# A change to a kernel

A Trainium2 kernel in Tile. Each change is traced through the code before it is run; then its result is given, and at the end why.

## The inputs

From the reference program:

~~~python
D_MODEL = 1024
BATCH = 1
SEQ = 512
DEPTH = 2
CTX_LEN = 256
GRID_W = 64
EPS = 1e-6
ROPE_BASE = 10000.0
Q_BLOCK = 128
f32 = jnp.float32
H_A = 4
DH_A = 64
DV_A = 2 * DH_A
A_W = H_A * DV_A
H_B = 4
DH_B = 128
B_W = H_B * DH_B
GDN_CHUNK = 64
CONV_K = 5
H_C = 8
DH_C = 128
WIN_R = 8
WIN_C = 16
MIX_ODD = H_C * DH_C
MIX_EVEN = A_W + B_W
EVEN_IN = 3 * A_W + 4 * B_W + 4 * H_B
EVEN_CUTS = [A_W, 2 * A_W, 3 * A_W, 3 * A_W + 3 * B_W, 3 * A_W + 4 * B_W]
FF_HIDDEN = ((8 * D_MODEL // 3 + 255) // 256) * 256
N_EVEN = (DEPTH + 1) // 2
N_ODD = DEPTH // 2
kernel_name = "hybrid_diffattn_gdn_natten_trunk"
_drawn_inputs = setup_inputs
def setup_inputs(seed: int = 0) -> dict:
    key = jax.random.key(seed)
    ks = jax.random.split(key, 24)
    d = D_MODEL
    nrm = lambda k, shape, s: jax.random.normal(k, shape, f32) * s
    dt = jnp.exp(jax.random.uniform(ks[17], (N_EVEN, 2, H_B), f32, math.log(1e-3), math.log(1e-1)))
    return {
        "x": nrm(ks[0], (BATCH, SEQ, d), 1.0),
        "c": nrm(ks[1], (BATCH, d), 1.0),
        "ctx": nrm(ks[2], (BATCH, CTX_LEN, d), 1.0),
        "c_ctx": nrm(ks[3], (d,), 1.0),
        "ada_w": nrm(ks[4], (DEPTH, d, 6 * d), 0.5 * d ** -0.5),
        "ada_b": nrm(ks[5], (DEPTH, 6 * d), 0.01),
        "norm_mix": 1.0 + nrm(ks[6], (DEPTH, d), 0.02),
        "norm_ffn": 1.0 + nrm(ks[7], (DEPTH, d), 0.02),
        "ffn_w_in": nrm(ks[8], (DEPTH, d, 2 * FF_HIDDEN), d ** -0.5),
        "ffn_w_out": nrm(ks[9], (DEPTH, FF_HIDDEN, d), FF_HIDDEN ** -0.5),
        "even_w_in": nrm(ks[10], (N_EVEN, d, EVEN_IN), d ** -0.5),
        "even_w_out": nrm(ks[11], (N_EVEN, MIX_EVEN, d), MIX_EVEN ** -0.5),
        "diff_qk_gain": 1.0 + nrm(ks[12], (N_EVEN, 2, DH_A), 0.02),
        "diff_lambda": nrm(ks[13], (N_EVEN, 4, DH_A), 0.1),
        "diff_subln": 1.0 + nrm(ks[14], (N_EVEN, DV_A), 0.02),
        "gdn_conv": nrm(ks[15], (N_EVEN, CONV_K, 3 * B_W), CONV_K ** -0.5),
        "gdn_a_log": jnp.log(jax.random.uniform(ks[16], (N_EVEN, 2, H_B), f32, 1.0, 16.0)),
        "gdn_dt_bias": dt + jnp.log(-jnp.expm1(-dt)),
        "gdn_norm": 1.0 + nrm(ks[18], (N_EVEN, DH_B), 0.02),
        "odd_w_in": nrm(ks[19], (N_ODD, d, 3 * MIX_ODD), d ** -0.5),
        "odd_w_out": nrm(ks[20], (N_ODD, MIX_ODD, d), MIX_ODD ** -0.5),
        "na_qk_gain": 1.0 + nrm(ks[21], (N_ODD, 2, DH_C), 0.02),
        "na_rpb": nrm(ks[22], (N_ODD, H_C, 2 * WIN_R - 1, 2 * WIN_C - 1), 0.02),
    }
def setup_inputs(seed=0):
    import zlib
    import numpy as np
    out = dict(_drawn_inputs(seed))
    spreads = {}
    factors = {'ada_b': 3.51,
     'norm_mix': 8.0,
     'norm_ffn': 6.656,
     'diff_qk_gain': 8.0,
     'diff_lambda': 8.0,
     'diff_subln': 58.067,
     'gdn_norm': 8.0,
     'na_qk_gain': 8.0,
     'na_rpb': 200.0}
    for name, (base, spread) in spreads.items():
        noise = np.random.default_rng([zlib.crc32(name.encode()), seed]).standard_normal(out[name].shape)
        drawn = base * np.exp(spread * noise) if base else spread * noise
        out[name] = __import__('jax').numpy.asarray(drawn.astype(out[name].dtype))
    for name, factor in factors.items():
        out[name] = (out[name] * factor).astype(out[name].dtype)
    return out
~~~

## The kernel

This version passes the check below. Parts that the changes do not touch are left out, as marked.

~~~python
import math
from contextlib import ExitStack
import concourse.bass as bass
import concourse.tile as tile
from concourse import mybir
F32 = mybir.dt.float32
F32R = mybir.dt.float32r
I32 = mybir.dt.int32
AF = mybir.ActivationFunctionType
ALU = mybir.AluOpType
AX = mybir.AxisListType
PSUM = bass.MemoryType.PSUM
D = 1024
NC_TOK = 256
NL_TOK = 512
NT = NC_TOK + NL_TOK
KT = 8
EPS = 1e-6
HID_T = 22
GROUPS = [(0, 6), (6, 5), (11, 6), (17, 5)]
CTX = slice(0, 256)
LAT = slice(256, 768)
# ... lines 23 to 26 left out
def const_layout():
# ... lines 28 to 40 left out
    for b in (16, 32, 64):
        c = np.arange(64)
        colf = 2 * b * (c // b) + c % b
        rp, rb = p // (2 * b), (p // b) % 2
# ... lines 45 to 54 left out
    return np.concatenate(parts, axis=1)
# ... lines 56 to 59 left out
def lab(name):
    LAB[0] = name
    MARK(name)
class Weave:
    SPAN = 30000
    def __init__(self, tc):
        self.tc = tc
        self.base = tc.cur_priority
        self.pc = {}
        self.t = 0.0
        self.s = []
        self.done = set()
    def add(self, gen, prio, name=None, after=(), cls=0):
# ... lines 73 to 97 left out
def build(tc, a, out, dbg=None):
    nc = tc.nc
    V, G, S, T, DMA = nc.vector, nc.gpsimd, nc.scalar, nc.tensor, nc.sync
    es = ExitStack()
    with es:
        cp = es.enter_context(tc.tile_pool(name="cp", bufs=1))
        hp = es.enter_context(tc.tile_pool(name="hp", bufs=1))
        wp = es.enter_context(tc.tile_pool(name="wp", bufs=4))
        def ct(name, shape, dt=F32):
            return cp.tile(shape, dt, name=name, tag=name)
        cst = ct("cst", [128, CONST.shape[1]])
        DMA.dma_start(out=cst, in_=a["cst"])
# ... lines 110 to 112 left out
        ident, ones = cc("ident"), cc("le")[:, 127:128]
# ... lines 114 to 121 left out
            st = wp.tile([128, n], F32, name="st", tag="st", bufs=2)
# ... lines 123 to 125 left out
        def wsplit(src, n):
            st = wstage(src, n)
            hi = wp.tile([128, n], F32R, name="whi", tag="whi", bufs=3)
            lo = wp.tile([128, n], F32R, name="wlo", tag="wlo", bufs=3)
            S.activation(out=hi, in_=st, func=AF.Copy)
            V.tensor_tensor(out=lo, in0=st, in1=hi.bitcast(F32), op=ALU.subtract)
            return hi, lo
        nops = []
        dep = mybir.DependencyInfo(mybir.DependencyClass.Sync, mybir.DependencyReason.DATA)
        def mm3(ps, pairs, pace=0):
            n = 3 * len(pairs)
            c = 0
            for wh, wl, xh, xl in pairs:
                for p, q in ((wh, xh), (wh, xl), (wl, xh)):
                    r = T.matmul(out=ps, lhsT=p, rhs=q, start=(c == 0), stop=(c == n - 1))
                    if pace and c % pace == 0 and len(nops) >= 2:
                        tc.add_manual_dep(r.ins, nops[-2].name, dep, reason="pace")
                    if pace and (c % pace == pace - 1 or c == n - 1):
                        g = G.engine_nop()
                        tc.add_manual_dep(g.ins, r.ins.name, dep, reason="pace")
                        nops.append(g.ins)
                    c += 1
        def rsqrt(pool, v, n, tag="rs"):
            y = pool.tile([128, n], F32, name="rs_y", tag=tag + "y")
            t = pool.tile([128, n], F32, name="rs_t", tag=tag + "t")
            vh = pool.tile([128, n], F32, name="rs_v", tag=tag + "v")
            V.tensor_scalar(out=y.bitcast(I32), in0=v.bitcast(I32), scalar1=1, scalar2=None, op0=ALU.logical_shift_right)
            V.tensor_scalar(out=y.bitcast(I32), in0=y.bitcast(I32), scalar1=-1.0, scalar2=float(0x5F375A86), op0=ALU.mult, op1=ALU.add)
            V.tensor_scalar(out=vh, in0=v, scalar1=-0.5, scalar2=None, op0=ALU.mult)
            for _ in range(3):
                V.tensor_tensor(out=t, in0=y, in1=y, op=ALU.mult)
                V.tensor_tensor(out=t, in0=t, in1=vh, op=ALU.mult)
                V.scalar_tensor_tensor(out=y, in0=t, scalar=1.5, in1=y, op0=ALU.add, op1=ALU.mult)
            return y
        scT = ct("scT", [128, KT, 32])
        V.memset(scT, 0.0)
        S.activation(out=scT[:, :, 0:2], in_=cvec, func=AF.Silu)
        scal = {}
# ... lines 164 to 166 left out
        def ada_gen(l, b, psp, mk, stage=None, gap=1200, kg=KT):
            lab(f"ada{l}{b}")
            sc = ct(f"scal{l}{b}", [128, 2, 16])
            for hf in range(2):
                row = cp.tile([128, 256], F32, name="adrow", tag="adrow")
                for k in range(KT):
                    st = (stage or wstage)(a["ada_w"][l, b, hf, k], 1024)
                    if k % kg == 0:
                        acc = psp.tile([128, 256], F32, name="adacc", tag=mk)
                    for j in range(4):
                        T.matmul(
                            out=acc[32 * j:32 * j + 32, :], lhsT=scT[:, k, :], rhs=st[:, 256 * j:256 * j + 256],
                            start=(k % kg == 0), stop=(k % kg == kg - 1), tile_position=(0, 32 * j),
                        )
                    if k == kg - 1:
                        V.tensor_copy(out=row, in_=acc)
                    elif k % kg == kg - 1:
                        V.tensor_tensor(out=row, in0=acc, in1=row, op=ALU.add)
                    yield 450, gap
                tp = psp.tile([128, 2, 128], F32, name="adtp", tag=mk)
                for q in range(2):
                    T.transpose(out=tp[:, q, :], in_=row[:, q * 128:q * 128 + 128], identity=ident)
                for s in range(2):
                    o = 16 * b + 8 * hf
                    V.tensor_tensor(
                        out=sc[:, s, 8 * hf:8 * hf + 8].rearrange("p (j q) -> p j q", q=2),
                        in0=tp.rearrange("p q (j u) -> p j q u", u=32)[:, :, :, s],
                        in1=ada_b[:, l, o:o + 8].rearrange("p (j q) -> p j q", q=2), op=ALU.add,
                    )
            names = [("sh_m", "sc_m"), ("g_m", "sh_f"), ("sc_f", "g_f")][b]
            for i, nm in enumerate(names):
                for s in range(2):
                    v = sc[:, s, 8 * i:8 * i + 8]
                    if nm.startswith("sc"):
                        w = 0 if nm == "sc_m" else 1
                        t = ct(f"gain{l}{w}{s}", [128, KT])
                        V.scalar_tensor_tensor(out=t, in0=v, scalar=1.0, in1=nrm[:, l, w, :], op0=ALU.add, op1=ALU.mult)
                        scal[l, "a_m" if w == 0 else "a_f", s] = t
                    else:
                        scal[l, nm, s] = v
            yield 500, 0
        def new_h(lat_only=False):
            hi = [hp.tile([128, NT], F32R, name=f"hhi{k}", tag=f"hhi{k}") for k in range(KT)]
            lo = [hp.tile([128, NT], F32R, name=f"hlo{k}", tag=f"hlo{k}") for k in range(KT)]
            return hi, lo
        def norm_mod(x, av, sv, pool, psp, mk, lat_only=False, perm=False):
            lab("norm")
            c0 = 256 if lat_only else 0
            tts = list(range(c0 // 128, 6))
            segs = ([] if lat_only else [(1, CTX)]) + [(0, LAT)]
            ssq = pool.tile([128, NT], F32, name="ssq", tag="ssq", bufs=1)
            for k in range(KT):
                sq = ssq if k == 0 else pool.tile([128, NT], F32, name="sq", tag="sq", bufs=2)
                S.activation(out=sq[:, c0:], in_=x[k][:, c0:], func=AF.Square)
                if k:
                    G.tensor_tensor(out=ssq[:, c0:], in0=ssq[:, c0:], in1=sq[:, c0:], op=ALU.add)
            sp = psp.tile([128, 512], F32, name="sp", tag=mk)
            for tt in tts:
                T.matmul(out=sp[:, tt:tt + 1], lhsT=ssq[:, tt * 128:tt * 128 + 128], rhs=ones, start=True, stop=True)
            ms = pool.tile([128, 6], F32, name="ms", tag="ms", bufs=1)
            t0 = tts[0]
            V.tensor_scalar(out=ms[:, t0:], in0=sp[:, t0:6], scalar1=1.0 / D, scalar2=EPS, op0=ALU.mult, op1=ALU.add)
            r = rsqrt(pool, ms[:, t0:], 6 - t0)
            rb = pool.tile([128, NT], F32, name="rb", tag="rb", bufs=1)
            for _, sl in segs:
                bp = psp.tile([128, 512], F32, name="bp", tag=mk)
                n = sl.stop - sl.start
                for i in range(n // 128):
                    c = sl.start // 128 + i - t0
                    T.matmul(out=bp[:, i * 128:i * 128 + 128], lhsT=r[:, c:c + 1].to_broadcast([128, 128]), rhs=ident, start=True, stop=True)
                S.activation(out=rb[:, sl], in_=bp[:, 0:n], func=AF.Copy)
            hi, lo = new_h()
            for k in range(KT):
                t = pool.tile([128, NT], F32, name="nt", tag="nt", bufs=2)
                for s, sl in segs:
                    o, i0, i1 = t[:, sl], x[k][:, sl], rb[:, sl]
                    if perm and s == 0:
                        o = o.rearrange("p (c r) -> p r c", r=8)
                        i0 = i0.rearrange("p (r c) -> p r c", r=8)
                        i1 = i1.rearrange("p (r c) -> p r c", r=8)
                    V.scalar_tensor_tensor(out=o, in0=i0, scalar=av[s][:, k:k + 1], in1=i1, op0=ALU.mult, op1=ALU.mult)
                    S.activation(out=hi[k][:, sl], in_=t[:, sl], func=AF.Identity, bias=sv[s][:, k:k + 1])
                    V.scalar_tensor_tensor(
                        out=lo[k][:, sl], in0=t[:, sl], scalar=sv[s][:, k:k + 1], in1=hi[k][:, sl].bitcast(F32),
# ... lines 251 to 256 stand in the diff
        dr = es.enter_context(tc.tile_pool(name="dr", bufs=1, space=bass.MemoryType.DRAM))
        kx.mixd = [dr.tile([128, NT], F32, name=f"mixd{i}", tag=f"mixd{i}") for i in range(4)]
        kx.mixa = [dr.tile([128, NT], F32, name=f"mixa{i}", tag=f"mixa{i}") for i in range(4)]
        kx.qkvd = [[dr.tile([128, 772], F32, name=f"qkvd{i}{z}", tag=f"qkvd{i}{z}") for z in range(3)] for i in range(4)]
        kx.x1d = [dr.tile([128, NT], F32, name=f"x1d{c}", tag=f"x1d{c}") for c in range(KT)]
        kx.rawd = [dr.tile([128, 6, 256], F32, name=f"rawd{i}", tag=f"rawd{i}") for i in range(6)]
        kx.sgd = [dr.tile([128, NT], F32, name=f"sgd{i}", tag=f"sgd{i}") for i in range(4)]
        with tc.tile_pool(name="x0", bufs=1) as x0p, tc.tile_pool(name="x0s", bufs=2, space=PSUM) as x0s:
            x = []
            for k in range(KT):
                t = x0p.tile([128, NT], F32, name=f"x0_{k}", tag=f"x0_{k}")
                DMA.dma_start(out=t, in_=a["xT"][:, k, :])
                x.append(t)
            def stage0(src, n):
                st = x0p.tile([128, n], F32, name="st0", tag="st0", bufs=12)
                if src is not None:
                    DMA.dma_start(out=st, in_=src)
                return st
            ada_block(0, 0, x0s, "a", stage=stage0)
            hi, lo = norm_mod(
                x, [scal[0, "a_m", 0], scal[0, "a_m", 1]], [scal[0, "sh_m", 0], scal[0, "sh_m", 1]], x0p, x0s, "n"
            )
        if dbg == "h0":
            for k in range(KT):
                t = cp.tile([128, 512], F32, name="dbg", tag="dbg")
                V.tensor_tensor(out=t, in0=hi[k][:, LAT].bitcast(F32), in1=lo[k][:, LAT].bitcast(F32), op=ALU.add)
                DMA.dma_start(out=out[:, k, :], in_=t)
            return
        x = l0_mixer(kx, hi, lo, es)
        if dbg == "x1":
            for k in range(KT):
                DMA.dma_start(out=out[:, k, :], in_=x[k][:, LAT])
            return
        if dbg == "c1":
            for k in range(KT):
# ... lines 292 to 310 stand in the diff
    tc, nc, a = kx.tc, kx.nc, kx.a
    V, G, S, T, DMA = nc.vector, nc.gpsimd, nc.scalar, nc.tensor, nc.sync
    DR = nc.gpsimd
    cc, ident, ones, wsplit, mm3, rsqrt, scal = kx.cc, kx.ident, kx.ones, kx.wsplit, kx.mm3, kx.rsqrt, kx.scal
    es, es2, es3 = ExitStack(), ExitStack(), ExitStack()
    with es:
        dn = es.enter_context(tc.tile_pool(name="dn", bufs=1))
        dp = es.enter_context(tc.tile_pool(name="dp", bufs=2, space=PSUM))
        mp = es2.enter_context(tc.tile_pool(name="mp", bufs=1))
        ma = es3.enter_context(tc.tile_pool(name="ma", bufs=1, side="right"))
        pp = es2.enter_context(tc.tile_pool(name="pp", bufs=2, space=PSUM))
        pq = es2.enter_context(tc.tile_pool(name="pq", bufs=1, space=PSUM))
        sp = es2.enter_context(tc.tile_pool(name="sp", bufs=1, space=PSUM))
        drp = es.enter_context(tc.tile_pool(name="drp", bufs=1, space=bass.MemoryType.DRAM))
        def mt(name, shape, bufs=1, dt=F32, tag=None):
            return mp.tile(shape, dt, name=name, tag=tag or name, bufs=bufs)
        def at(name, shape, bufs=1, dt=F32, tag=None):
            return ma.tile(shape, dt, name=name, tag=tag or name, bufs=bufs)
        def dps(n):
            return dp.tile([128, n], F32, name="d", tag="d")
        def pps(shape):
            return pp.tile(shape, F32, name="m", tag="m")
        def qps(shape):
            return pq.tile(shape, F32, name="p", tag="p")
        def load(name, shape):
            t = mt(name, shape)
            DMA.dma_start(out=t, in_=a[name])
# ... lines 338 to 367 left out
        def vpair(i):
# ... lines 369 to 371 left out
            for k0, k1 in ((0, 3), (3, 6), (6, 8)) if i == 0 else ((0, 4), (4, 8)):
                wh, wl = wsplit(a[f"w0v{i}"][:, k0 * n:k1 * n], (k1 - k0) * n)
# ... lines 374 to 386 left out
        def fm_unit(src, evict):
            wh, wl = wsplit(src, 1024)
# ... lines 389 to 579 left out
        def b_inv(h, d):
# ... lines 581 to 583 left out
            for b in (16, 32, 64):
                msk = cc(("yf" if d == 0 else "yb") + str(b))
                xsel = X.rearrange("p c (P two b) -> p (c P) two b", two=2, b=b)[:, :, d, :]
                np_ = 64 // b
# ... lines 588 to 614 left out
        def b_scan(h, d):
# ... lines 616 to 649 left out
            for stp, c in enumerate(order):
                u = mt("u", [128, 128], bufs=2)
                up = pps([128, 2, 128])
# ... lines 653 to 659 left out
                if stp < 5:
                    kg = mt("kg", [128, 128], bufs=2)
# ... lines 662 to 704 left out
        def a_dense(h):
            lab(f"Ad{h}")
            ws = [wsplit(a["w0qk"][h, half], 1024) for half in range(2)]
# ... lines 708 to 722 left out
        def a_prep(h, t0, ar):
            lab(f"Ap{h}")
            ss = at("ass", [128, 8])
            sq = scratch()[:, 0:512]
# ... lines 727 to 732 left out
            for z in range(2):
                av = ar[:, :, 128 * z:128 * z + 128].rearrange("p t (m f) -> p t m f", f=64)
                G.tensor_tensor(out=av, in0=av, in1=again[:, z, :].unsqueeze(1).unsqueeze(1).to_broadcast([128, 2, 2, 64]), op=ALU.mult)
            if t0 >= 2:
                xv = ar.rearrange("p t (g f two) -> p t g f two", g=4, two=2)
# ... lines 738 to 750 left out
            def fin():
                keep = LAB[0]
                lab(f"Ap{h}")
                for z in range(2):
                    ps = dps(256).rearrange("p (t i) -> p t i", i=128)
                    av = ar[:, :, 128 * z:128 * z + 128]
# ... lines 757 to 765 left out
        def g_unit(h):
            lab(f"G{h}")
            sg = dn.tile([128, 776], F32, name="cin", tag="cin", bufs=1)[:, 0:NT]
# ... lines 769 to 772 left out
        def sps(shape):
            return sp.tile(shape, F32, name="t", tag="t")
        lab("setupA")
        again = at("again", [128, 2, 64])
        DMA.dma_start(out=again, in_=a["again"])
        dlam = at("dlam", [128, 4, 64], tag="e", bufs=2)
        DMA.dma_start(out=dlam, in_=a["dlam"])
        subl = at("subl", [128, 1])
        DMA.dma_start(out=subl, in_=a["subl"])
# ... lines 782 to 785 left out
        V.tensor_tensor(out=lamt, in0=dl[:, :, 0, :], in1=dl[:, :, 1, :], op=ALU.mult)
        V.tensor_reduce(out=lam2, in_=lamt, op=ALU.add, axis=AX.X)
        S.activation(out=lam2, in_=lam2, func=AF.Exp)
        V.tensor_tensor(out=nlam, in0=lam2[:, 1:2], in1=lam2[:, 0:1], op=ALU.subtract)
        V.tensor_scalar(out=nlam, in0=nlam, scalar1=-LAM_INIT, scalar2=None, op0=ALU.add)
        subs = at("subs", [128, 1])
        V.tensor_scalar(out=subs, in0=subl, scalar1=1.0 - LAM_INIT, scalar2=None, op0=ALU.mult)
        def etile():
            return at("e", [128, NT], bufs=2)
        def a_attn(h):
# ... lines 796 to 809 left out
            def score(u, m):
# ... lines 811 to 816 left out
                ps = sp.tile([128, 1024], F32, name="S", tag="S")
# ... lines 818 to 822 left out
                nm = u.nm[:, m:m + 1]
# ... lines 824 to 835 left out
            def fin(u):
# ... lines 837 to 844 left out
                ov = sps([128, 128])
# ... lines 846 to 893 left out
        hi2, lo2 = {}, {}
        def split(k, m):
            hi2[k] = kx.hp.tile([128, NT], F32R, name=f"hhi{k}", tag=f"hhi{k}")
            lo2[k] = kx.hp.tile([128, NT], F32R, name=f"hlo{k}", tag=f"hlo{k}")
# ... lines 898 to 907 left out
        def out_part(xc, c, wh, wl, wo, kts):
            for s, sl in ((1, CTX), (0, LAT)):
                ps = dps(sl.stop - sl.start)
                mm3(ps, [
                    (wh[:, wo + 128 * i:wo + 128 * i + 128], wl[:, wo + 128 * i:wo + 128 * i + 128], hi2[k][:, sl], lo2[k][:, sl])
                    for i, k in enumerate(kts)
                ])
                V.scalar_tensor_tensor(
                    out=xc[:, sl], in0=ps, scalar=scal[0, "g_m", s][:, c:c + 1], in1=xc[:, sl], op0=ALU.mult, op1=ALU.add,
                )
        def out1():
# ... lines 919 to 924 left out
            for c in range(KT):
                xc = dn.tile([128, 776], F32, name="xc", tag=("cin", "xc")[c % 2])[:, 0:NT]
                DMA.dma_start(out=xc, in_=a["xT"][:, c, :])
                wh, wl = wsplit(a["w0outa"][c], 768)
                out_part(xc, c, wh, wl, 0, range(6))
                DMA.dma_start(out=kx.x1d[c], in_=xc)
# ... lines 931 to 938 left out
        for i, (nm, gen, deps) in enumerate(units):
            w.add(aged(filled(gen, fill.get(nm, 0))), 10 + i, nm, deps, DENSE)
# ... lines 941 to 947 left out
            w.add(b_post(h), 4, f"post{h}", {f"scan{h}0", f"scan{h}1"}, 0)
            deps = {f"Ap{h}"} | ({"vp1"} if h == 2 else set()) | ({f"att{h - 1}"} if h else set())
            w.add(a_attn(h), 5, f"att{h}", deps, 2)
        w.run()
        tc.cur_priority = w.pc[DENSE]
        es3.close()
# ... lines 954 to 972 stand in the diff
def full_ap(t):
    f = t[:]
    return bass.AP(f.tensor, f.offset, [[128, 128], [CS, 6], [1, 128]])
# ... lines 976 to 1000 stand in the diff
                ws = []
                for z in range(2):
                    ada_step()
                    lab(f"ffi{l}{gi}")
# ... lines 1005 to 1059 stand in the diff
                    for k in range(KT)
                ])
                evict(tt, ps)
        def head(h, qraw):
            hp2 = h % 2
            lab(f"L{h}d")
            raw = lp.tile([128, 10, 128], F32, name="raw", tag="raw", bufs=1)
            vt = lp.tile([128, 6, 128], F32, name="vt", tag="vt", bufs=2)
            ws = [wsplit(a["w1kv"][h, half], 1024) for half in range(2)]
            def ev(tt, ps):
                S.activation(out=raw[:, tt, :], in_=ps[:, 0:128], func=AF.Copy)
                S.activation(out=vt[:, tt, :], in_=ps[:, 128:256], func=AF.Copy)
            tm(ws, range(6), ev)
            bin_ = lp.tile([128, 256], F32, name="bin", tag="bin", bufs=2)
            bed = lp.tile([128, 128], F32, name="bed", tag="bed", bufs=2)
            DMA.dma_start(out=bin_, in_=a["rin"][h])
            DMA.dma_start(out=bed, in_=a["red"][h])
            lab(f"L{h}p")
            sq = lp.tile([128, 10, 128], F32, name="sq", tag="sq", bufs=1)
            S.activation(out=sq[:, 0:6, :], in_=raw[:, 0:6, :], func=AF.Square)
            S.activation(out=sq[:, 6:10, :], in_=qraw[:, :, 128 * hp2:128 * hp2 + 128], func=AF.Square)
            ss = lp.tile([128, 10], F32, name="ss", tag="ss", bufs=1)
            V.tensor_reduce(out=ss, in_=sq, op=ALU.add, axis=AX.X)
            V.tensor_scalar(out=ss, in0=ss, scalar1=1.0 / 128.0, scalar2=EPS, op0=ALU.mult, op1=ALU.add)
            r = kx.rsqrt(lp, ss, 10, tag="lr")
            V.tensor_scalar(out=r[:, 6:10], in0=r[:, 6:10], scalar1=128.0 ** -0.5, scalar2=None, op0=ALU.mult)
            G.tensor_tensor(out=raw[:, 0:6, :], in0=raw[:, 0:6, :], in1=r[:, 0:6].unsqueeze(2).to_broadcast([128, 6, 128]), op=ALU.mult)
            G.tensor_tensor(out=raw[:, 6:10, :], in0=qraw[:, :, 128 * hp2:128 * hp2 + 128],
# ... lines 1088 to 1105 stand in the diff
                    T.matmul(out=sc[0:64, 128:384], lhsT=qf[:, 0:64], rhs=kf[:, 0:256], start=True, stop=True)
                    T.matmul(out=sc[64:128, 128:384], lhsT=qf[:, 448:512], rhs=kf[:, 0:256], start=True, stop=True)
                else:
                    q = qf[:, 64 + 128 * qi:192 + 128 * qi]
                    T.matmul(out=sc[:, 0:256], lhsT=q, rhs=kf[:, 256 + 128 * qi:512 + 128 * qi], start=True, stop=True)
                    T.matmul(out=sc[:, 256:512], lhsT=q, rhs=kf[:, 0:256], start=True, stop=True)
                V.tensor_tensor(out=sc[:, 0:nl], in0=sc[:, 0:nl], in1=bed if edge else bin_, op=ALU.add)
                mx = lp.tile([128, 1], F32, name="mx", tag="mx", bufs=2)
                sm = lp.tile([128, 1], F32, name="sm", tag="sm", bufs=2)
                V.tensor_reduce(out=mx, in_=sc[:, 0:n], op=ALU.max, axis=AX.X)
                V.tensor_scalar(out=mx, in0=mx, scalar1=-1.0, scalar2=None, op0=ALU.mult)
                E = lp.tile([128, 512], F32, name="E", tag="E", bufs=2)
# ... lines 1118 to 1130 stand in the diff
                    T.matmul(out=ov[:, 0:64], lhsT=vt[:, 2, :], rhs=PT[:, 0, 0:64], start=False, stop=False)
                    T.matmul(out=ov[:, 64:128], lhsT=vt[:, 5, :], rhs=PT[:, 0, 64:128], start=False, stop=True)
                    segs = [(0, 64, 0), (64, 128, 448)]
                else:
                    for j, (vi, pi) in enumerate(((2 + qi, 0), (3 + qi, 1), (0, 2), (1, 3))):
                        T.matmul(out=ov, lhsT=vt[:, vi, :], rhs=PT[:, pi, :], start=(j == 0), stop=(j == 3))
                    segs = [(0, 128, 64 + 128 * qi)]
                for o0, o1, q0 in segs:
                    w = o1 - o0
                    S.activation(out=mixh[h][:, q0:q0 + w], in_=ov[:, o0:o1], func=AF.Copy)
                    V.tensor_tensor(out=mixl[h][:, q0:q0 + w], in0=ov[:, o0:o1], in1=mixh[h][:, q0:q0 + w].bitcast(F32), op=ALU.subtract)
        qraw = None
        for h in range(8):
            if h % 2 == 0:
                qraw = lp.tile([128, 4, 256], F32, name="qraw", tag="qraw", bufs=2)
                ws = [wsplit(a["w1q"][h // 2, half], 1024) for half in range(2)]
# ... lines 1147 to 1163 stand in the diff
    f = np.ascontiguousarray
    o = {}
    o["cst"] = f(CONST)
    xt = np.concatenate([g["ctx"][0], g["x"][0]], axis=0).T
    o["xT"] = f(xt.reshape(KT, 128, NT).transpose(1, 0, 2))
    cv = np.stack([g["c"][0], g["c_ctx"]], axis=-1)
    o["cT"] = f(cv.reshape(KT, 128, 2).transpose(1, 0, 2))
    o["ada_w"] = f(g["ada_w"].reshape(2, KT, 128, 3, 2, 1024).transpose(0, 3, 4, 1, 2, 5))
    o["ada_b"] = f(g["ada_b"].reshape(2, 48, 128).transpose(2, 0, 1))
    nr = np.stack([g["norm_mix"], g["norm_ffn"]], axis=1)
    o["nrm"] = f(nr.reshape(2, 2, KT, 128).transpose(3, 0, 1, 2))
    def fm(w, cols):
        kt = w.shape[0] // 128
        return w[:, cols].reshape(kt, 128, 128).transpose(1, 0, 2).reshape(128, kt * 128)
    def tmw(w):
        n = w.shape[1]
# ... lines 1180 to 1182 left out
    o["w0v0"] = f(tm8(np.concatenate([w[:, 1024:1280], w[:, 3584:3600]], axis=1)))
    o["w0v1"] = f(tm8(w[:, 1280:1536]))
    o["w0qk"] = f(np.stack([tmw(np.concatenate([w[:, 128 * h:128 * h + 128], w[:, 512 + 128 * h:640 + 128 * h]], axis=1)) for h in range(4)]))
    sl = lambda c: slice(c, c + 128)
    o["w0b"] = f(np.stack([np.stack([fm(w, sl(1536 + 512 * z + 128 * h)) for z in (1, 0, 2)]) for h in range(4)]))
    o["w0g"] = f(np.stack([fm(w, sl(3072 + 128 * h)) for h in range(4)]))
    wo = g["even_w_out"][0]
    rows = [slice(128 * k, 128 * k + 128) for k in (0, 1, 2, 4, 5, 6, 3, 7)]
    wo = np.concatenate([wo[r] for r in rows])
    o["w0outa"] = f(np.stack([fm(wo[:768], sl(128 * c)) for c in range(8)]))
    o["w0outb"] = f(wo[768:].reshape(2, 128, 2, 4, 128).transpose(2, 1, 3, 0, 4).reshape(2, 128, 1024))
    o["wfi"] = f(np.stack([np.stack([np.stack([fm(g["ffn_w_in"][l], sl(2816 * z + 128 * t)) for z in range(2)]) for t in range(22)]) for l in range(2)]))
    for gi, (t0, ng) in enumerate(GROUPS):
        o[f"wfo{gi}"] = f(np.stack([np.stack([fm(g["ffn_w_out"][l][128 * t0:128 * (t0 + ng)], sl(128 * c)) for c in range(8)]) for l in range(2)]))
# ... lines 1197 to 1203 stand in the diff
    o["dtb"] = bc(g["gdn_dt_bias"][0].reshape(8), (8,))
    o["dlam"] = bc(g["diff_lambda"][0], (4, 64))
    o["again"] = bc(g["diff_qk_gain"][0], (2, 64))
    o["subl"] = f(g["diff_subln"][0].reshape(128, 1))
    o["gdnn"] = f(g["gdn_norm"][0].reshape(128, 1))
    o["nag"] = f(g["na_qk_gain"][0].T)
    rp = g["na_rpb"][0]
    q = np.arange(128)
    ql, qr = q // 8, q % 8
    k = np.arange(256)
# ... lines 1214 to 1217 left out
    rin = rp[:, dr, np.clip(dc + 7, 0, 30)]
    o["rin"] = f(np.where(ok[None], rin, np.float32(NEG)).astype(np.float32))
    k = np.arange(128)
    kl, kr = k // 8, k % 8
    dr = kr[None, :] - qr[:, None] + 7
    qc = np.where(q < 64, q // 8, 56 + (q - 64) // 8)
    kc = np.where((q < 64)[:, None], kl[None, :], 48 + kl[None, :])
# ... lines 1225 to 1242 left out
~~~

## The check

Each version is built for the chip and then run in the instruction-level simulator with its race detector on. The run must end, and the outputs must be finite and agree with the reference within bounds. A version can fail by a data race, a semaphore race, a deadlock, NaN or inf, wrong values, a read of memory that it has not written, or a refusal by the build. The simulator fills memory that was never written with NaN and refuses most reads of bytes that still belong to an earlier tile. Tile gives a tile its slot at its first write; tiles of one tag take their slots in the order in which the code first writes them, while other ready work may be reordered; a deadlock over slots is found when the kernel is built.

## Change 1, to the kernel above

~~~diff
--- before.py
+++ after.py
@@ -251,6 +251,54 @@
                         op0=ALU.add, op1=ALU.subtract,
                     )
             return hi, lo
+        class Norm:
+            def __init__(self, x, l, w, pool, ps, segs):
+                self.x, self.pool, self.ps, self.segs = x, pool, ps, segs
+                self.av = [scal[l, "a_" + w, s] for s in range(2)]
+                self.sv = [scal[l, "sh_" + w, s] for s in range(2)]
+                self.ssq = [None] * len(segs)
+                self.h = None
+            def tile(self, name, n, bufs=1):
+                return self.pool.tile([128, n], F32, name=name, tag=name, bufs=bufs)
+            def acc(self, k, i, eng=None):
+                s, sl, view = self.segs[i]
+                n = sl.stop - sl.start
+                first = self.ssq[i] is None
+                if first:
+                    self.ssq[i] = self.tile(f"ssq{i}", n)
+                sq = self.ssq[i] if first else self.tile("sq", 256, 2)
+                v = view(self.x[k])
+                S.activation(out=sq.rearrange("p (a b) -> p a b", b=v.shape[2]) if len(v.shape) == 3 else sq, in_=v, func=AF.Square)
+                if not first:
+                    (eng or G).tensor_tensor(out=self.ssq[i], in0=self.ssq[i], in1=sq, op=ALU.add)
+            def finish(self, i):
+                s, sl, view = self.segs[i]
+                n = sl.stop - sl.start
+                m = n // 128
+                if self.h is None:
+                    self.h = new_h()
+                hi, lo = self.h
+                sp = self.ps.tile([128, 8], F32, name="sp", tag="C")
+                for j in range(m):
+                    T.matmul(out=sp[:, j:j + 1], lhsT=self.ssq[i][:, 128 * j:128 * j + 128], rhs=ones, start=True, stop=True)
+                ms = self.tile("ms", m)
+                V.tensor_scalar(out=ms, in0=sp[:, 0:m], scalar1=1.0 / D, scalar2=EPS, op0=ALU.mult, op1=ALU.add)
+                r = rsqrt(self.pool, ms, m)
+                rb = self.ps.tile([128, n], F32, name="rb", tag="C")
+                for j in range(m):
+                    T.matmul(out=rb[:, 128 * j:128 * j + 128], lhsT=r[:, j:j + 1].to_broadcast([128, 128]), rhs=ident, start=True, stop=True)
+                for k in range(KT):
+                    t = self.tile("nt", 256, 2)
+                    v = view(self.x[k])
+                    o, rv = t, rb
+                    if len(v.shape) == 3:
+                        o, rv = (z.rearrange("p (a b) -> p a b", b=v.shape[2]) for z in (t, rb))
+                    V.scalar_tensor_tensor(out=o, in0=v, scalar=self.av[s][:, k:k + 1], in1=rv, op0=ALU.mult, op1=ALU.mult)
+                    S.activation(out=hi[k][:, sl], in_=t, func=AF.Identity, bias=self.sv[s][:, k:k + 1])
+                    V.scalar_tensor_tensor(
+                        out=lo[k][:, sl], in0=t, scalar=self.sv[s][:, k:k + 1], in1=hi[k][:, sl].bitcast(F32),
+                        op0=ALU.add, op1=ALU.subtract,
+                    )
         env = dict(locals())
         import types
         kx = types.SimpleNamespace(**env)
@@ -292,19 +340,38 @@
                 DMA.dma_start(out=out[:, k, 0:256], in_=x[k][:, CTX])
                 DMA.dma_start(out=out[:, k, 256:512], in_=x[k][:, CTX])
             return
-        ffn(kx, x, 0, False)
+        n1 = []
+        def next_norm():
+            n1.append(kx.Norm(x, 1, "m", kx.np, kx.gs, SEG_PERM))
+            return n1[0]
+        ffn(kx, x, 0, kx.n0, next_norm)
         if dbg == "x2":
             for k in range(KT):
                 DMA.dma_start(out=out[:, k, :], in_=x[k][:, LAT])
             return
-        l1_mixer(kx, x)
+        n2 = l1_mixer(kx, x, n1[0])
         if dbg == "x3":
             for k in range(KT):
                 DMA.dma_start(out=out[:, k, :], in_=x[k][:, LAT])
             return
-        ffn(kx, x, 1, True)
+        ffn(kx, x, 1, n2, None)
         for k in range(KT):
             DMA.dma_start(out=out[:, k, :], in_=x[k][:, LAT])
+class PS:
+    BUFS = {"A": 3, "B": 3, "C": 2}
+    def __init__(self, pool):
+        self.pool = pool
+    def tile(self, shape, dt=F32, name=None, tag=None):
+        return self.pool.tile(shape, dt, name=name, tag=tag, bufs=self.BUFS[tag])
+def seg(s, a, b):
+    return (s, slice(a, b), lambda x: x[:, a:b])
+def pview(x, a, b):
+    return x[:, LAT].rearrange("p (r c) -> p c r", r=8)[:, a // 8:b // 8, :]
+def pseg(a, b):
+    return (0, slice(256 + a, 256 + b), lambda x: pview(x, a, b))
+SEG_NAT = [seg(1, 0, 256), seg(0, 256, 512), seg(0, 512, 768)]
+SEG_PERM = [seg(1, 0, 256), pseg(0, 256), pseg(256, 512)]
+SEG_LAT = [pseg(0, 256), pseg(256, 512)]
 def tok_off(c):
     return 128 * c if c < 2 else 260 + 128 * (c - 2)
 def l0_mixer(kx, hi, lo, xes):
@@ -954,19 +1021,37 @@
         xp = xes.enter_context(tc.tile_pool(name="xp", bufs=1, side="right"))
         x = [xp.tile([128, NT], F32, name=f"x{k}", tag=f"x{k}") for k in range(KT)]
         lab("out2")
+        wo = [wsplit(a["w0outb"][z], 1024) for z in range(2)]
+        for c in range(KT):
+            DMA.dma_start(out=x[c], in_=kx.x1d[c])
         mix_in(6, kx.mixa[3])
         g = kx.wstage(None, 1024)[:, 0:NT]
         DMA.dma_start(out=g, in_=kx.sgd[3])
         m = last[0].rearrange("p c i -> p (c i)")
         V.tensor_tensor(out=m, in0=m, in1=g, op=ALU.mult)
         split(7, m)
-        for z in range(2):
-            wh, wl = wsplit(a["w0outb"][z], 1024)
-            for c in range(4 * z, 4 * z + 4):
-                DMA.dma_start(out=x[c], in_=kx.x1d[c])
-                out_part(x[c], c, wh, wl, 256 * (c % 4), [6, 7])
         es2.close()
         w.close()
+    kx.np = xes.enter_context(tc.tile_pool(name="np", bufs=1, side="right"))
+    kx.gs = PS(xes.enter_context(tc.tile_pool(name="gs", bufs=1, space=PSUM)))
+    kx.n0 = kx.Norm(x, 0, "f", kx.np, kx.gs, SEG_NAT)
+    for i, (s, sl, idx) in enumerate(((1, CTX, (0,)), (0, LAT, (1, 2)))):
+        lab("out2")
+        for c in range(KT):
+            ps = kx.gs.tile([128, sl.stop - sl.start], F32, name="o", tag="AB"[c % 2])
+            wh, wl = wo[c // 4]
+            o = 256 * (c % 4)
+            mm3(ps, [
+                (wh[:, o + 128 * i:o + 128 * i + 128], wl[:, o + 128 * i:o + 128 * i + 128], hi2[k][:, sl], lo2[k][:, sl])
+                for i, k in enumerate((6, 7))
+            ])
+            V.scalar_tensor_tensor(
+                out=x[c][:, sl], in0=ps, scalar=scal[0, "g_m", s][:, c:c + 1], in1=x[c][:, sl], op0=ALU.mult, op1=ALU.add,
+            )
+            for q in idx:
+                kx.n0.acc(c, q, V if c >= 5 else G)
+        for q in idx:
+            kx.n0.finish(q)
     return x
 DEFER = 3
 CS = 8 * (16 * 128 + 16)
@@ -976,25 +1061,56 @@
 def diag_ap(t):
     f = t[:]
     return bass.AP(f.tensor, f.offset, [[16 * 128 + 16, 48], [128, 16], [1, 16]])
-def ffn(kx, x, l, lat_only):
+def ffn(kx, x, l, nm, next_norm):
     tc, nc, a = kx.tc, kx.nc, kx.a
     V, G, S, T, DMA = nc.vector, nc.gpsimd, nc.scalar, nc.tensor, nc.sync
-    scal = kx.scal
-    segs = [(0, LAT)] if lat_only else [(1, CTX), (0, LAT)]
-    with tc.tile_pool(name="fp", bufs=2) as fp, tc.tile_pool(name="fs", bufs=2, space=PSUM) as fs:
-        hi, lo = kx.norm_mod(
-            x, [scal[l, "a_f", 0], scal[l, "a_f", 1]], [scal[l, "sh_f", 0], scal[l, "sh_f", 1]], fp, fs, "ax", lat_only
-        )
+    scal, gs = kx.scal, kx.gs
+    lat = l == 1
+    segs = [(0, LAT)] if lat else [(1, CTX), (0, LAT)]
+    fine = [(s, sl) for s, sl, _ in nm.segs]
+    hi, lo = nm.h
+    def xv(c, sl):
+        return pview(x[c], sl.start - 256, sl.stop - 256) if lat else x[c][:, sl]
+    with tc.tile_pool(name="fp", bufs=2) as fp:
         def astage(src, n):
             st = fp.tile([128, n], F32, name="ast", tag="ast", bufs=2)
             DMA.dma_start(out=st, in_=src)
             return st
         def adas():
             for b in range(3):
-                yield from kx.ada_gen(1, b, fs, "ax", stage=astage, kg=KT)
+                yield from kx.ada_gen(1, b, gs, "C", stage=astage, kg=KT)
         ada_it = adas() if l == 0 else iter(())
         def ada_step():
             next(ada_it, None)
+        def up(mh, ml, ws, sl):
+            n = sl.stop - sl.start
+            pss = []
+            for z in range(2):
+                ps = gs.tile([128, n], F32, name="f", tag="AB"[z])
+                wh, wl = ws[z]
+                kx.mm3(ps, [
+                    (wh[:, k * 128:k * 128 + 128], wl[:, k * 128:k * 128 + 128], hi[k][:, sl], lo[k][:, sl])
+                    for k in range(KT)
+                ])
+                pss.append(ps)
+            sg = fp.tile([128, n], F32, name="sg", tag="sg", bufs=2)
+            S.activation(out=sg, in_=pss[0], func=AF.Silu)
+            V.tensor_tensor(out=sg, in0=pss[1], in1=sg, op=ALU.mult)
+            S.activation(out=mh[:, sl], in_=sg, func=AF.Copy)
+            V.tensor_tensor(out=ml[:, sl], in0=sg, in1=mh[:, sl].bitcast(F32), op=ALU.subtract)
+        def down(mids, c, ws, s, sl, i):
+            wh, wl = ws
+            ps = gs.tile([128, sl.stop - sl.start], F32, name="f", tag="AB"[i % 2])
+            kx.mm3(ps, [
+                (wh[:, k * 128:k * 128 + 128], wl[:, k * 128:k * 128 + 128], mh[:, sl], ml[:, sl])
+                for k, (mh, ml) in enumerate(mids)
+            ])
+            o = xv(c, sl)
+            if lat:
+                ps = ps.rearrange("p (c r) -> p c r", r=8)
+            V.scalar_tensor_tensor(
+                out=o, in0=ps, scalar=scal[l, "g_f", s][:, c:c + 1], in1=o, op0=ALU.mult, op1=ALU.add,
+            )
         for gi, (t0, ng) in enumerate(GROUPS):
             mids = []
             for t in range(t0, t0 + ng):
@@ -1005,55 +1121,50 @@
                     ws.append(kx.wsplit(a["wfi"][l, t, z], 1024))
                 mh = fp.tile([128, NT], F32R, name="mh", tag="mh", bufs=8)
                 ml = fp.tile([128, NT], F32R, name="ml", tag="ml", bufs=8)
-                for s, sl in segs:
-                    n = sl.stop - sl.start
-                    pss = []
-                    for z in range(2):
-                        ps = fs.tile([128, n], F32, name="f", tag="f", bufs=6)
-                        wh, wl = ws[z]
-                        kx.mm3(ps, [
-                            (wh[:, k * 128:k * 128 + 128], wl[:, k * 128:k * 128 + 128], hi[k][:, sl], lo[k][:, sl])
-                            for k in range(KT)
-                        ])
-                        pss.append(ps)
-                    sg = fp.tile([128, n], F32, name="sg", tag="sg", bufs=2)
-                    S.activation(out=sg, in_=pss[0], func=AF.Silu)
-                    V.tensor_tensor(out=sg, in0=pss[1], in1=sg, op=ALU.mult)
-                    S.activation(out=mh[:, sl], in_=sg, func=AF.Copy)
-                    V.tensor_tensor(out=ml[:, sl], in0=sg, in1=mh[:, sl].bitcast(F32), op=ALU.subtract)
+                for s, sl in (segs if t else fine):
+                    up(mh, ml, ws, sl)
                 mids.append((mh, ml))
-            for c in range(KT):
+            tail = 3 if gi == len(GROUPS) - 1 and next_norm else 0
+            nn = next_norm() if tail else None
+            cnt = 0
+            for c in range(KT - tail):
                 ada_step()
                 lab(f"ffo{l}{gi}")
-                wh, wl = kx.wsplit(a[f"wfo{gi}"][l, c], 128 * ng)
+                ws = kx.wsplit(a[f"wfo{gi}"][l, c], 128 * ng)
                 for s, sl in segs:
-                    n = sl.stop - sl.start
-                    ps = fs.tile([128, n], F32, name="f", tag="f", bufs=6)
-                    kx.mm3(ps, [
-                        (wh[:, k * 128:k * 128 + 128], wl[:, k * 128:k * 128 + 128], mids[k][0][:, sl], mids[k][1][:, sl])
-                        for k in range(ng)
-                    ])
-                    V.scalar_tensor_tensor(
-                        out=x[c][:, sl], in0=ps, scalar=scal[l, "g_f", s][:, c:c + 1], in1=x[c][:, sl],
-                        op0=ALU.mult, op1=ALU.add,
-                    )
-def l1_mixer(kx, x):
+                    down(mids, c, ws, s, sl, cnt)
+                    cnt += 1
+                if nn:
+                    for q in range(3):
+                        nn.acc(c, q)
+            if tail:
+                for _ in range(8):
+                    ada_step()
+                cs = range(KT - tail, KT)
+                wss = {c: kx.wsplit(a[f"wfo{gi}"][l, c], 128 * ng) for c in cs}
+                for q, sls in ((0, (CTX,)), (1, (LAT,))):
+                    lab(f"ffo{l}{gi}")
+                    for c in cs:
+                        for sl in sls:
+                            down(mids, c, wss[c], 1 - q, sl, cnt)
+                            cnt += 1
+                        for i in ((0,), (1, 2))[q]:
+                            nn.acc(c, i, V)
+                    for i in ((0,), (1, 2))[q]:
+                        nn.finish(i)
+def l1_mixer(kx, x, nm):
     tc, nc, a = kx.tc, kx.nc, kx.a
     V, G, S, T, DMA = nc.vector, nc.gpsimd, nc.scalar, nc.tensor, nc.sync
-    scal, ident, mm3, wsplit = kx.scal, kx.ident, kx.mm3, kx.wsplit
-    with tc.tile_pool(name="l1n", bufs=1) as np_, tc.tile_pool(name="l1ns", bufs=2, space=PSUM) as nps:
-        hi, lo = kx.norm_mod(
-            x, [scal[1, "a_m", 0], scal[1, "a_m", 1]], [scal[1, "sh_m", 0], scal[1, "sh_m", 1]], np_, nps, "m", perm=True
-        )
-    with tc.tile_pool(name="l1", bufs=2) as lp, tc.tile_pool(name="l1d", bufs=3, space=PSUM) as dp, \
-            tc.tile_pool(name="l1s", bufs=2, space=PSUM) as sp, tc.tile_pool(name="l1m", bufs=3, space=PSUM) as pp:
+    scal, ident, mm3, wsplit, gs = kx.scal, kx.ident, kx.mm3, kx.wsplit, kx.gs
+    hi, lo = nm.h
+    with tc.tile_pool(name="l1", bufs=2) as lp:
         nag = lp.tile([128, 2], F32, name="nag", tag="nag", bufs=1)
         DMA.dma_start(out=nag, in_=a["nag"])
         mixh = [lp.tile([128, 512], F32R, name=f"mh{k}", tag=f"mh{k}", bufs=1) for k in range(KT)]
         mixl = [lp.tile([128, 512], F32R, name=f"ml{k}", tag=f"ml{k}", bufs=1) for k in range(KT)]
         def tm(ws, tts, evict):
             for tt in tts:
-                ps = dp.tile([128, 256], F32, name="d", tag="d")
+                ps = gs.tile([128, 256], F32, name="d", tag="A")
                 mm3(ps, [
                     (hi[k][:, tt * 128:tt * 128 + 128], lo[k][:, tt * 128:tt * 128 + 128],
                      ws[k // 4][0][:, (k % 4) * 256:(k % 4) * 256 + 256], ws[k // 4][1][:, (k % 4) * 256:(k % 4) * 256 + 256])
@@ -1088,18 +1199,18 @@
                             in1=r[:, 6:10].unsqueeze(2).to_broadcast([128, 4, 128]), op=ALU.mult)
             T_ = lp.tile([128, 10, 128], F32, name="T_", tag="T_", bufs=2)
             for c0, c1, z in ((0, 4, 1), (4, 6, 1), (6, 10, 0)):
-                ps = pp.tile([128, 4, 128], F32, name="m", tag="m")
+                ps = gs.tile([128, 4, 128], F32, name="m", tag="B")
                 for i in range(c1 - c0):
                     T.transpose(out=ps[:, i, :], in_=raw[:, c0 + i, :], identity=ident)
                 S.activation(out=T_[:, c0:c1, :], in_=ps[:, 0:c1 - c0, :], func=AF.Copy, scale=nag[:, z:z + 1])
             lab(f"L{h}a")
             kf = T_[:, 0:6, :].rearrange("p t i -> p (t i)")
             qf = T_[:, 6:10, :].rearrange("p t i -> p (t i)")
-            for qi in range(4):
+            for qi in (3, 0, 1, 2):
                 edge = qi == 3
                 nl = 128 if edge else 256
                 n = nl + 256
-                sc = sp.tile([128, 512], F32, name="sc", tag="sc")
+                sc = gs.tile([128, 512], F32, name="sc", tag="C")
                 if edge:
                     T.matmul(out=sc[0:64, 0:128], lhsT=qf[:, 0:64], rhs=kf[:, 256:384], start=True, stop=True)
                     T.matmul(out=sc[64:128, 0:128], lhsT=qf[:, 448:512], rhs=kf[:, 640:768], start=True, stop=True)
@@ -1118,13 +1229,13 @@
                 S.activation(out=E[:, 0:n], in_=sc[:, 0:n], func=AF.Exp, bias=mx, accum_out=sm)
                 V.reciprocal(out=sm, in_=sm)
                 G.tensor_scalar(out=E[:, 0:n], in0=E[:, 0:n], scalar1=sm, scalar2=None, op0=ALU.mult)
-                tp = pp.tile([128, 4, 128], F32, name="m", tag="m")
+                tp = gs.tile([128, 4, 128], F32, name="m", tag="B")
                 nt = n // 128
                 for i in range(nt):
                     T.transpose(out=tp[:, i, :], in_=E[:, 128 * i:128 * i + 128], identity=ident)
                 PT = lp.tile([128, 4, 128], F32, name="PT", tag="PT", bufs=2)
                 S.activation(out=PT[:, 0:nt, :], in_=tp[:, 0:nt, :], func=AF.Copy)
-                ov = pp.tile([128, 128], F32, name="m", tag="m")
+                ov = gs.tile([128, 128], F32, name="m", tag="B")
                 if edge:
                     T.matmul(out=ov, lhsT=vt[:, 0, :], rhs=PT[:, 1, :], start=True, stop=False)
                     T.matmul(out=ov, lhsT=vt[:, 1, :], rhs=PT[:, 2, :], start=False, stop=False)
@@ -1147,17 +1258,35 @@
                 tm(ws, range(2, 6), lambda tt, ps: S.activation(out=qraw[:, tt - 2, :], in_=ps, func=AF.Copy))
             head(h, qraw)
         lab("out1")
-        for c in range(KT):
-            wh, wl = wsplit(a["w1out"][c], 1024)
-            ps = dp.tile([128, 512], F32, name="d", tag="d")
+        n2 = kx.Norm(x, 1, "f", kx.np, gs, SEG_LAT)
+        def oproj(c, wh, wl, hs, a0, a1, i):
+            ps = gs.tile([128, a1 - a0], F32, name="o", tag="A")
             mm3(ps, [
-                (wh[:, k * 128:k * 128 + 128], wl[:, k * 128:k * 128 + 128], mixh[k], mixl[k]) for k in range(KT)
+                (wh[:, k * 128:k * 128 + 128], wl[:, k * 128:k * 128 + 128], mixh[h][:, a0:a1], mixl[h][:, a0:a1])
+                for k, h in enumerate(hs)
             ])
-            xv = x[c][:, LAT].rearrange("p (r c) -> p r c", r=8)
+            o = pview(x[c], a0, a1)
             V.scalar_tensor_tensor(
-                out=xv, in0=ps.rearrange("p (c r) -> p r c", r=8), scalar=scal[1, "g_m", 0][:, c:c + 1], in1=xv,
+                out=o, in0=ps.rearrange("p (c r) -> p c r", r=8), scalar=scal[1, "g_m", 0][:, c:c + 1], in1=o,
                 op0=ALU.mult, op1=ALU.add,
             )
+        TAIL = 3
+        for c in range(KT - TAIL):
+            wh, wl = wsplit(a["w1outa"][c], 896)
+            oproj(c, wh, wl, range(7), 0, 512, c)
+        wt = {c: wsplit(a["w1outa"][c], 896) for c in range(KT - TAIL, KT)}
+        for c, (wh, wl) in wt.items():
+            oproj(c, wh, wl, range(7), 0, 256, c)
+        wb = wsplit(a["w1outb"], 1024)
+        for half in range(2):
+            if half:
+                for c, (wh, wl) in wt.items():
+                    oproj(c, wh, wl, range(7), 256, 512, c)
+            for c in range(KT):
+                oproj(c, wb[0][:, 128 * c:128 * c + 128], wb[1][:, 128 * c:128 * c + 128], (7,), 256 * half, 256 * half + 256, c)
+                n2.acc(c, half, V if c >= 5 else G)
+            n2.finish(half)
+    return n2
 def layout(inp):
     import numpy as np
     g = {k: np.asarray(v) for k, v in inp.items()}
@@ -1197,7 +1326,9 @@
     w = g["odd_w_in"][0]
     o["w1q"] = f(np.stack([tmw(w[:, 256 * i:256 * i + 256]) for i in range(4)]))
     o["w1kv"] = f(np.stack([tmw(np.concatenate([w[:, sl(1024 + 128 * h)], w[:, sl(2048 + 128 * h)]], axis=1)) for h in range(8)]))
-    o["w1out"] = f(np.stack([fm(g["odd_w_out"][0], sl(128 * c)) for c in range(8)]))
+    wo = g["odd_w_out"][0]
+    o["w1outa"] = f(np.stack([fm(wo[:896], sl(128 * c)) for c in range(8)]))
+    o["w1outb"] = f(wo[896:])
     o["convw"] = f(g["gdn_conv"][0].reshape(5, 12, 128).transpose(2, 1, 0))
     bc = lambda v, s: f(np.broadcast_to(v[None], (128,) + s))
     o["alog"] = bc(g["gdn_a_log"][0].reshape(8), (8,))
~~~

### Trace

1. The hunks in order.
   - `Norm` is added. It uses SBUF tags `ssq{i}`, `sq` (2 slots), `ms`, `nt` (2 slots) and the rsqrt tags in `np`, PSUM tag `C`, and new `hhi{k}`/`hlo{k}` tiles.
   - The driver passes norms between `ffn` and `l1_mixer`.
   - `PS`, `pview` and the `SEG_*` lists are added; `PS` has 3+3+2 slots.
   - In l0 the last projection moves after the `with`, holds `wo` (two `whi`/`wlo` pairs), and writes `x` through tags `A` and `B`.
   - `ffn` gets `up`, `down` and a tail of three columns, with `wss` holding three weight pairs.
   - `l1_mixer` draws all PSUM from `gs`, visits `qi` as 3, 0, 1, 2, and splits its output projection into `w1outa` and `w1outb`.
   - `layout` writes `w1outa` (896 rows) and `w1outb` (128 rows).

2. Does PSUM fit? `BUFS = {"A": 3, "B": 3, "C": 2}` makes 8 slots, and no tile exceeds [128, 512] F32, which is 2 KiB. That is 8 banks of 8. `gs` is opened after the `with es` of l0 has ended, so `dp` is gone and `es2.close()` has freed the others. `fs`, `l1ns`, `l1d`, `l1s` and `l1m` are removed. It fits exactly.

3. Are the operands of `Norm` legal? `acc` adds `ssq` and `sq` on G or V, both SBUF tiles. In `finish`, `in0=v` is SBUF and `in1=rv` is PSUM, so VectorE has one PSUM tensor input. In `SEG_PERM` and `SEG_LAT`, `pview(x, 0, 256)` has shape [128, 32, 8]. `t` and `rb` are rearranged with b=8 to [128, 32, 8], so the shapes agree. `sp` is [128, 8] and columns 0 and 1 are written before `sp[:, 0:m]` with m=2 is read. Nothing unwritten is read there.

4. Are the scalars present before each `Norm` is built? `n1` needs `scal[1, "a_m", s]` and `scal[1, "sh_m", s]`, set by `ada_gen(1, 0)`. One b takes 16 + 1 = 17 steps, all three take 51. Before `next_norm()` in group 3, `ffn` has made 44 steps in the up part and 24 in the down parts, 68 in all. They are written. `n2` needs `a_f` and `sh_f` of layer 1, also covered by those 51.

5. In l0, could `n0.finish(0)` block on `hi2`? It calls `new_h()`, and its writes to `hhi6` and `hhi7` reuse the single slots of `hi2[6]` and `hi2[7]`, which the LAT pass (i=1) still reads. So `hi[6]` waits for eight LAT matmul groups that the code writes later. Those groups need tags `A` and `B`, released by `scalar_tensor_tensor` on x, and `wo`, already loaded. They need no `C`, `nt` or `hhi` tile. Their `sq` tiles follow only `sq` tiles of the CTX pass, which complete by themselves. Ready work may pass the blocked writes, and `finish(0)` then goes on. The wait ends; no cycle is closed here.

6. Weight slots in l0 and the `ffn` tail. `hi = wp.tile([128, n], F32R, name="whi", tag="whi", bufs=3)` gives three pairs. `wo` holds two, and no printed `wsplit` follows until `ffn`. In the tail, `wss` covers c = 5, 6, 7, exactly three pairs, and no other `wsplit` comes before their last reads in `nn`'s loop. The first one afterwards is in `l1_mixer`. Both places close on the count of three.

7. The `ffn` tail and the old `hi`. `nn.finish(0)` rewrites `hhi{k}` while `down` reads only `mids` and `wss`, so all readers of `nm.h` are earlier in the code. That closes. In `down`, `lat` uses `pview` with offset `sl.start - 256`, 0 to 512, giving [128, 64, 8]; `ps` is rearranged to the same shape.

8. `l1_mixer` heads. Three transposed groups take `B` in turn, each drained by `S.activation`; `tp` and `ov` follow on `B`, `sc` on `C`. Each is read before its third successor on `B`, or its second on `C`, is needed. With `qi` = 3 first, `sc[:, 0:384]` is written whole by four matmuls, and `PT[:, 0:3, :]` is all that the edge reads. No fault there.

9. Output projection: count the live weight pairs.
   - The first loop, c = 0 to 4, takes and releases one pair per trip.
   - `wt = {c: wsplit(a["w1outa"][c], 896) for c in range(KT - TAIL, KT)}` takes pairs for c = 5, 6, 7: all three slots.
   - Each is read by `oproj(c, wh, wl, range(7), 0, 256, c)`, and read again at half 1 by `oproj(c, wh, wl, range(7), 256, 512, c)`.
   - Between them stands `wb = wsplit(a["w1outb"], 1024)`, a fourth pair of the same tags with `bufs=3`.

   The tag decides the slot, not n (896 or 1024). So the first write of `wb[0]`, `S.activation(out=hi, ...)`, needs the slot of `wt[5]`, whose release depends on all its accessors, the half 1 matmuls included.

10. Can the half 1 `wt` matmuls run ahead of `wb`, as in step 5? They do not read `wb`. But their output is `ps = gs.tile([128, a1 - a0], F32, name="o", tag="A")`, also tag `A`. In code order, tag `A` gets three `wt` tiles for columns 0:256, then eight half 0 tiles from `wb` (c = 0 to 7), and only then the `wt` tiles for 256:512. Tiles of one tag are first written in that order. The first half 0 tile is written by a matmul with `lhsT=wb[0][:, 0:128]`. So:
    - `wb` waits for `wt[5]` to be released;
    - `wt[5]` waits for its half 1 matmul;
    - that matmul's `A` tile waits behind eight tiles first written from `wb`.

    The ring is closed. Unlike step 5, the later reader shares a tag with the blocked work, so reordering cannot open it. `wlo` has the same three slots and the same ring.

11. `layout`. `fm(wo[:896], ...)` gives 7·128 = 896 columns, and `f(wo[896:])` is [128, 1024], matching both `wsplit` calls. The contraction over heads 0 to 6 and then (7,) is complete, so values would not differ for this reason.

12. Weighing. The only fault found is the slot ring of steps 9 and 10, certain on every schedule, and met while the slots are assigned at build, before any simulation. The l0 wait on `hhi6` is a lesser worry. Forecast: the build should report a deadlock over the `whi`/`wlo` slots in the layer 1 output projection.

Verdict before the run: it deadlocks (chance of passing: 4 in 100).

### Result

The version deadlocked.

~~~text
DeadlockException: Deadlock detected!
Tile whi_15654 (needed by I-15656, InstActivation from kernel.py::130) is waiting for a slot of tag 'whi' (without tag= or offset=, a tile's tag is its name) of pool 'wp' (bufs=3); all of that tag's slots are held by whi_15567, whi_15573, whi_15579.
Tile st_15989 (needed by I-15990, InstDMACopy from kernel.py::124) is waiting for a slot of tag 'st' (without tag= or offset=, a tile's tag is its name) of pool 'wp' (bufs=2); all of that tag's slots are held by st_15652, st_15983.
If the tiles on a line above must be live at the same time, raise bufs= for their tag or give some of them another tag.
  line 1369, in kernel: with tile.TileContext(nc, schedule_with_timeline_sim=True) as tc:
~~~

## Trying a fix

Steps 9 and 10 found it: whi_15654 is `wb[0]`; whi_15567, whi_15573 and whi_15579 are the three `wt` pairs. The `st` line is likely its consequence. At most two `wt` pairs may span `wb`; `TAIL = 2` supplies this without more SBUF.

~~~diff
--- before.py
+++ after.py
@@ -1271,5 +1271,5 @@
                 op0=ALU.mult, op1=ALU.add,
             )
-        TAIL = 3
+        TAIL = 2
         for c in range(KT - TAIL):
             wh, wl = wsplit(a["w1outa"][c], 896)
~~~

Two `wt` pairs and `wb` fill exactly three slots of `whi` and `wlo`; `wb` takes the slot of column 5, whose only `oproj` call comes earlier. Column 5 is still summed over heads 0 to 6 and then 7, before `n2.acc`. No memory is added. The remaining risk is a later fault that the failed build hid, in the second `ffn` or in simulation, which outweighs any risk in the count itself. Chance of passing: 88 in 100.

The patched version passed the check.

The run confirms that three pairs are enough: the patched version, not run on a chip, builds and passes, so nothing hid behind the deadlock. It cures the fault. The try speaks of the only `oproj` call of column 5; that holds for its `w1outa` pair, while the column still has two later calls that read `wb`, one in each half. The patch gives up only the split of column 5's product over heads 0 to 6: its columns 256:512 are now computed before `wb`, no longer in half 1. The product over head 7 stays split. Raising `bufs=3` of both weight tags in `wsplit` to 4 would keep `TAIL = 3`, if SBUF has room; that was not tried.

## Why change 1 failed

A tile keeps its slot until its last use, and `wsplit` gives `whi` and `wlo` three slots each (`bufs=3`), whatever the width. Pairs read on both sides of a new `wsplit` therefore count together with the new one where their late readers depend on it, through data or through the order of first writes on a tag, as on tag `A` here. Before the change, the output projection took one pair per trip, read it for all 512 columns in that trip, and carried none across another `wsplit`.

On a chip. The build stops while the instructions are being ordered, so no program exists and nothing reaches a chip.

The trace in hindsight. Steps 9 and 10 decided it, and both hold: the count of four pairs on three slots, then tag `A` as the reason why reordering cannot open the ring. Of the two weight tags the message names only `whi`; that `wlo` has the same ring fits the code, but the run does not report it. The trace did not foresee the `st` line, which likely follows from the same wait. The worry that step 12 kept about `hhi6` is settled for this check: the patched version keeps those lines and passes. The same holds for the three pairs in `wss` of step 6. Steps 9 and 10 rest on printed lines; the count for `wo` in step 6 could not see the left-out lines of `mix_in` and `split`.

To carry over. When a change holds weight tiles for a second pass, count the live tiles of their tag, including any allocated between the two passes, against `bufs`. If one is too many, check whether a late reader depends on the blocked tile, through data or through the order of first writes on a tag, as its output tile does here. If that holds for every tile that has one of the tag's slots, the ring is closed; if no late reader does, other ready work may pass the blocked write and the wait can end.
